# Gated retention and pooling block followed by a product-key expert layer

A Trainium2 kernel in raw Bass, and a series of changes to it. Each change is traced through the code, then its result is given.

Five engine programs run side by side and are ordered by counting semaphores alone. The tensor engine fills PSUM banks with projections; the scalar engine empties tiles counted by `act_full` and `act_emptied`, the vector engine those counted by `dve_full` and `dve_emptied`. For each of four heads, a scan of ten steps in two directions keeps its running state in `S`, with scores in banks 4 and 5, outputs in 2 and 3, and state increments in 6 and 7. The sync engine streams weights through two `ring` slots, loads each head's starting state and stores its new state. Twelve overlapped phases then prepare a chunk, take expert dot products for the one before and sum expert rows for the one before that.

## The inputs

The reference program's inputs, by name, type and shape:

~~~text
x_prompt: float32 [1, 256, 1024]
x_sample: float32 [1, 1024, 1024]
state_ret: float32 [1, 1, 2, 4, 128, 256]
c: float32 [1, 1024]
c_ctx: float32 [1024]
w_mod: float32 [1, 1024, 6144]
b_mod: float32 [1, 6144]
norm_g: float32 [1, 2, 1024]
w_in: float32 [1, 1024, 10240]
w_out: float32 [1, 1024, 1024]
gmlp_ws: float32 [1, 4, 128, 128]
gmlp_b: float32 [1, 4, 128]
gmlp_ln_g: float32 [1, 1024]
pool_w: float32 [1, 4, 256, 256]
pool_scale: float32 [1, 1024]
ret_decay: float32 [1, 2, 4]
peer_wq: float32 [1, 1024, 2048]
peer_subkeys: float32 [1, 8, 2, 128, 128]
peer_u: float32 [1, 16384, 1024]
peer_v: float32 [1, 16384, 1024]
final_norm_g: float32 [1024]
~~~

## The kernel

This version passes the check below. Parts that the changes do not touch are left out, as marked.

~~~python
from contextlib import ExitStack, contextmanager
import numpy as np
import concourse.bass as bass
from concourse import mybir
ALU = mybir.AluOpType
ACT = mybir.ActivationFunctionType
AX = mybir.AxisListType
F32 = mybir.dt.float32
U32 = mybir.dt.uint32
ds = bass.ds
P = 128
D = 1024
KD = D // P
CTX = 256
LAT = 1024
T = CTX + LAT
NC = T // P
CC = CTX // P
EPS = 1e-6
GRID_W = 64
WINDOWS = (2, 4, 8, 16)
G = len(WINDOWS)
GW = D // G
HEADS = 4
DK = 128
DV = 256
PH = 8
NK = 128
TOP = 16
SLOTS = 8
UW = 512
LOWEST = -3.0e38
U_MOD, U_A, U_HEAD, U_Z, U_POOL, U_GB, U_OUT = 0, 12, 18, 26, 28, 36, 38
T_HT = 0
T_A = T_HT + 24
T_C = T_A + 60
HEAD_TILES = 26
T_Z = T_C + HEADS * HEAD_TILES
T_POOL = T_Z + 20
T_GB = T_POOL + 20
T_BC = T_GB + 20
T_MT = T_BC + 16
T_END = T_MT + 24
D_MOD = 0
D_MIX = D_MOD + 12
D_PW = D_MIX + 20
D_OUT = D_PW + 20
D_END = D_OUT + 20
TMP_A = 0
TMP_C = TMP_A + 20
TMP_HEAD = 15
TMP_GB = TMP_C + HEADS * TMP_HEAD
SEGS = ((0, 2, 0), (2, 4, 1), (6, 4, 1))
def box_matrix(n, w):
    a, b = w // 2, w - 1 - w // 2
    at = np.arange(n)
    return ((at[:, None] >= at[None, :] - a) & (at[:, None] <= at[None, :] + b)).astype(np.float64)
def pool_constants():
    rows = LAT // GRID_W
    lat = np.zeros((G, 2, P, LAT // P, UW), np.float32)
    ctx = np.zeros((P, G, CC, CTX), np.float32)
    for g, w in enumerate(WINDOWS):
        r, c = box_matrix(rows, w), box_matrix(GRID_W, w)
        m = np.kron(r / r.sum(0), c / c.sum(0)) - np.eye(LAT)
        lat[g] = m.reshape(LAT // P, P, 2, UW).transpose(2, 1, 0, 3)
        m = box_matrix(CTX, w)
        m = m / m.sum(0) - np.eye(CTX)
        ctx[:, g] = m.reshape(CC, P, CTX).transpose(1, 0, 2)
    return lat.reshape(2 * G, P, KD * UW), ctx.reshape(P, G * CC * CTX)
def pool_sources(g, half):
    w = WINDOWS[g]
    a, b = w // 2, w - 1 - w // 2
    rows = LAT // GRID_W
    first, last = half * rows // 2 - a, (half + 1) * rows // 2 - 1 + b
    return range(max(first, 0) // 2, min(last, rows - 1) // 2 + 1)
class Steps:
    def __init__(self, eng, sem, gate):
        self.eng, self.sem, self.gate, self.base, self.n = eng, sem, gate, 0, 0
    def wait(self, sem, value):
        self.eng.wait_ge(sem, value)
        if not isinstance(value, int):
            self.eng.sem_inc(self.gate, 1)
    def step(self, ins):
        self.n += 1
        return ins.then_inc(self.sem, 1)
    def settle(self):
        self.wait(self.sem, self.base + self.n)
    def link(self, ins):
        self.step(ins)
        self.settle()
    @contextmanager
    def loop(self, trips, per_trip):
        base, n = self.base, self.n
        with self.eng.Fori(0, trips) as i:
            if per_trip:
                self.base = base + i * per_trip
            yield i
            assert self.n - n == per_trip, (self.n - n, per_trip)
        self.base, self.n = base, n + per_trip * trips
def build(nc, a):
    with ExitStack() as ctx:
        def sb(name, shape, dt=F32):
            return ctx.enter_context(nc.sbuf_tensor(name, shape, dt))
        def sem(name):
            return ctx.enter_context(nc.semaphore(name))
        HT0, RING0, GC0, A0, R0, AEND = 0, 10240, 18432, 20480, 30720, 43776
        arena = sb("arena", [P, AEND])
        def view(at, n, text=None, **kw):
            v = arena[:, at:at + n]
            return v.rearrange(text, **kw) if text else v
# ... lines 111 to 114 left out
        A = view(A0, NC * D, "p (c d) -> p c d", c=NC)
        Z = view(R0, NC * D, "p (c d) -> p c d", c=NC)
        PT = view(R0 + NC * D, 2 * T, "p (b t) -> p b t", b=2)
# ... lines 118 to 120 left out
        O = view(R0 + 2 * T + NC * DV, NC * 2 * DV, "p (c r d) -> p c r d", c=NC, r=2)
# ... lines 122 to 125 left out
        S = view(r1 + 768, 8 * DV, "p (g r b d) -> p g r b d", g=2, r=2, b=2)
# ... lines 127 to 173 left out
        def early(n):
            early_at[0] += n
            assert early_at[0] <= NC * P
            return late[:, early_at[0] - n:early_at[0]]
# ... lines 178 to 187 left out
        gch = early(2 * HEADS)
        colf = early(2)
        ssq = early(2 * NC)
        rms = early(2 * NC)
        rst = early(2 * NC)
        one = sb("one", [P, 12])
        rsum = sb("rsum", [P, 2, PH])
        ps = ctx.enter_context(nc.psum_tensor("ps", [P, 8, 512], F32))
        names = """in_x in_const ring_0 ring_1 in_gc in_mctx in_pw in_psc in_state in_xagain in_fg
            in_subk in_wq xo_in x1_stored state_out y_stored
            act_full act_emptied dve_full dve_emptied tmp_free
            silu_done mod_done x_squared x_ms x_std x_normed
            ln_var ln_std ln_done pool_consts decay_in lg_exp lg_u lg_ln lg_done rel_done exps_done
            mask_done gate_a_done s_init kt_full kd_done sc_full sm_done qd_done o_full o_done kv_full
            state_done o_ms o_std o_ready pt_ready diag_ready row_diag merged z_done
            x1_done bc_done credit idx_done u_free v_free v_diag act_done gelu_done ls_done exp_done
            w_done gsm_done vacc_full vacc_free y_ms y_std y_done h2_done h2_trans h2T_done h2_sq
            h2_ms h2_std qp_full qp_done qpT_full qpT_done sc2_full sc2_free staged
            pe_gate act_gate dve_gate pool_gate sp_gate act_step dve_step pool_step""".split()
        s = {n: sem(n) for n in names}
        u_in = [sem(f"u_in_{i}") for i in range(SLOTS)]
        v_in = [sem(f"v_in_{i}") for i in range(SLOTS)]
        x1_in = [sem(f"x1_in_{i}") for i in range(2)]
        ring_in = [s["ring_0"], s["ring_1"]]
        x1d = nc.dram_tensor("x1_scratch", [NC, P, D], F32, kind="Internal").ap()
        block = ctx.enter_context(nc.Block())
        def phases(eng_steps, phase, per_pair):
            for p in range(4):
                phase(p, p % 2, p // 2)
            with eng_steps.loop((NC - 4) // 2, per_pair) as m:
                for par in range(2):
                    phase(m * 2 + 4 + par, par, m + 2)
            for p in (NC, NC + 1):
                phase(p, p % 2, p // 2)
        def does(p):
            if not isinstance(p, int):
                return True, True, True
            return p < NC, 1 <= p <= NC, p >= 2
        @block.sync
        def _(sp):
            st = Steps(sp, s["sp_gate"], s["sp_gate"])
            for c in range(NC):
                sp.dma_start(A[:, c, :], a["x"][c]).then_inc(s["in_x"], 16)
            def unit(src, slot, used_by, count):
                if used_by is not None:
                    sp.wait_ge(s[used_by], count)
                sp.dma_start(ring[:, slot].rearrange("p k n -> p (k n)"), src).then_inc(ring_in[slot], 16)
# ... lines 235 to 241 left out
            with sp.Fori(0, 2) as i:
                for slot in range(2):
                    unit(a["wa"][i * 2 + 2 + slot], slot, "act_full", i * 20 + (T_A + 10 * (slot + 1)))
            with sp.Fori(0, HEADS) as h:
                for slot in range(2):
                    unit(a["whead"][h * 2 + slot], slot, "act_full",
                         h * HEAD_TILES + (T_C - (10, 0)[slot]))
                sp.wait_ge(s["act_full"], h * HEAD_TILES + T_C)
                sp.dma_start(gcb.rearrange("p k n -> p (k n)"), a["wgc"][h]).then_inc(s["in_gc"], 16)
                sp.wait_ge(s["state_done"], h * (2 * NC))
                sp.wait_ge(s["o_full"], h * (2 * NC))
                sp.wait_ge(s["dve_emptied"], D_PW)
                for r in range(2):
                    sp.dma_start(S[:, 1, r, 0, :], a["state"][r, h]).then_inc(s["in_state"], 16)
                sp.wait_ge(s["state_done"], h * (2 * NC) + 2 * CC)
                for r in range(2):
                    sp.dma_start(a["new_state"][r, h], S[:, 0, r, 0, :]).then_inc(s["state_out"], 16)
            sp.wait_ge(s["ln_done"], 1)
            sp.dma_start(rowbc[:, :], a["psc"]).then_inc(s["in_psc"], 16)
            unit(a["wz"][0], 0, "act_full", T_Z - 5)
# ... lines 262 to 267 left out
            for g in range(G):
                for half in range(2):
                    unit(a["mlat"][2 * g + half], half, "act_full",
                         T_POOL + 5 * (g - 1) + 3 + 2 * half if g else T_Z + 10 * (half + 1))
            for slot in range(2):
                unit(a["wgb"][slot], slot, "act_full", T_POOL + 5 * (G - 1) + 3 + 2 * slot)
            for slot in range(2):
                unit(a["wout"][slot], slot, "act_full", T_GB + 10 * (slot + 1))
            sp.wait_ge(s["dve_emptied"], D_OUT)
            sp.dma_start(subk, a["subk"]).then_inc(s["in_subk"], 16)
            sp.dma_start(rowbc[:, :], a["fg"]).then_inc(s["in_fg"], 16)
            sp.wait_ge(s["act_emptied"], T_END)
            for c in range(NC):
                sp.dma_start(A[:, c, :], a["x"][c]).then_inc(s["in_xagain"], 16)
            for c in range(NC):
                sp.wait_ge(s["x1_done"], NC + c + 1)
                sp.dma_start(x1d[c], A[:, c, :]).then_inc(s["x1_stored"], 16)
            sp.wait_ge(s["x1_stored"], 16 * NC)
            for k in range(KD):
                sp.dma_start(wq[:, k, :], a["wq"][k]).then_inc(s["in_wq"], 16)
            def phase(p, par, k):
                prep, dots, sums = does(p)
                if prep:
                    if not isinstance(p, int) or p >= 2:
                        sp.wait_ge(s["act_done"], p - 1)
                    sp.dma_start(h2[:, par, :], x1d[p]).then_inc(x1_in[par], 16)
                if sums:
                    sp.wait_ge(s["y_done"], p - 2)
                    sp.dma_start(xo, x1d[p - 2]).then_inc(s["xo_in"], 16)
                    sp.wait_ge(s["y_done"], p - 1)
                    sp.dma_start(a["y"][p - 2], yb).then_inc(s["y_stored"], 16)
            phases(st, phase, 0)
            sp.wait_ge(s["y_stored"], 16 * NC)
            sp.wait_ge(s["state_out"], 16 * 2 * HEADS)
        @block.gpsimd
        def _(pool):
# ... lines 304 to 346 left out
                        st.settle()
                        for j in range(TOP):
                            for side, chunk, table, slot, free, landed in tables:
                                st.wait(free, chunk * P + pair * (2 * TOP) + (odd * TOP + j + 1))
                                g.indirect_dma_start(
                                    out=slot[:, j % SLOTS, :], out_offset=None, in_=table,
                                    in_offset=bass.IndirectOffsetOnAxis(
                                        ap=stage[:, odd, side, j:j + 1], axis=0),
                                ).then_inc(landed[j % SLOTS], 16)
            def phase(p, par, k):
                _, dots, sums = does(p)
                tables = []
                if dots:
                    st.wait(s["idx_done"], (p - 1) * PH + PH)
                    tables.append((0, p - 1, a["peer_u"], uslot, s["u_free"], u_in))
                if sums:
                    tables.append((1, p - 2, a["peer_v"], vslot, s["v_free"], v_in))
                if tables:
                    gathers(p, tables)
            phases(st, phase, 2 * 2 * PH)
        @block.scalar
        def _(eng):
            st = Steps(eng, s["act_step"], s["act_gate"])
            A_ = nc.scalar.activation
            for dst, name in ((cond[:, :], "cond"), (bmod[:, :], "bmod"), (ng[:, :], "ng"),
                              (decay[:, :], "decay"), (rowbc[:, :], "lng"), (mix[:, :], "mix"),
                              (bsp[:, :], "bsp")):
                eng.dma_start(dst, a[name]).then_inc(s["in_const"], 16)
            eng.wait_ge(s["in_const"], 16 * 7)
            A_(scond.rearrange("p k j -> p (k j)"), cond[:, :], ACT.Silu).then_inc(s["silu_done"], 1)
            eng.wait_ge(s["decay_in"], 1)
            A_(lg[:, 1, :], lg[:, 0, :], ACT.Exp, scale=-1.0).then_inc(s["lg_exp"], 1)
            eng.wait_ge(s["lg_u"], 1)
            A_(lg[:, 3, :], lg[:, 2, :], ACT.Ln).then_inc(s["lg_ln"], 1)
            eng.wait_ge(s["lg_done"], 1)
            eng.wait_ge(s["pool_consts"], 1)
            for r in range(2):
                for h in range(HEADS):
# ... lines 385 to 391 left out
            eng.sem_inc(s["exps_done"], 1)
            eng.wait_ge(s["in_x"], 16 * NC)
            for c in range(NC):
                st.step(A_(Z[:, c, :], A[:, c, :], ACT.Square, accum_out=ssq[:, c:c + 1]))
            st.settle()
            eng.sem_inc(s["x_squared"], 1)
            eng.wait_ge(s["x_ms"], 1)
            A_(rms[:, 0:NC], rms[:, NC:2 * NC], ACT.Sqrt).then_inc(s["x_std"], 1)
            def full(t):
                st.wait(s["act_full"], t + 1)
            eng.wait_ge(s["mod_done"], 1)
            for k in range(KD):
                for n, (c0, cn, j) in enumerate(SEGS):
# ... lines 405 to 414 left out
            for j in range(2):
                for c in range(NC):
                    t = T_A + 20 + j * NC + c
                    full(t)
                    A_(A[:, c, j * UW:(j + 1) * UW], ps[:, t % 4, :],
                       ACT.Gelu_apprx_tanh).then_inc(s["act_emptied"], 1)
            eng.wait_ge(s["ln_var"], 1)
            A_(rms[:, 0:NC], rms[:, NC:2 * NC], ACT.Sqrt).then_inc(s["ln_std"], 1)
            def gates(t0, m0, units, func, drain=False):
                for n in range(units * NC):
                    full(t0 + n)
                    if isinstance(m0, int) and m0 + n < 4:
                        pass
                    elif drain and n < 4:
                        st.wait(s["tmp_free"], m0)
                    else:
                        st.wait(s["tmp_free"], m0 + n - 3)
                    bank = (t0 + n) % 4 if isinstance(t0, int) else None
                    A_(tmp[:, n % 4, :], ps[:, bank, :], func).then_inc(s["act_emptied"], 1)
            gates(T_A + 40, TMP_A, 2, ACT.Sigmoid)
            per_scan = NC * 2
            with st.loop(HEADS, 0) as h:
                base = h * HEAD_TILES + T_C
                eng.wait_ge(s["dve_emptied"], D_PW)
                st.wait(s["tmp_free"], h * TMP_HEAD + TMP_C)
                for n in range(6):
# ... lines 441 to 453 left out
                for it in range(NC):
# ... lines 455 to 461 left out
                    for r in range(2):
                        n = h * per_scan + (2 * it + r)
                        c = scan_chunk(it, r)
                        st.wait(s["o_full"], n + 1)
                        A_(O[:, c, r, :], ps[:, 2 + r, 0:DV], ACT.Copy)
                        A_(ps[:, 2 + r, 0:DV], ps[:, 2 + r, 0:DV], ACT.Square,
# ... lines 468 to 470 left out
                for n in range(15):
# ... lines 472 to 475 left out
                    A_(tmp[:, n % 4, :], ps[:, loc % 4, :],
                       ACT.Silu if n < 10 else ACT.Sigmoid).then_inc(s["act_emptied"], 1)
            eng.wait_ge(s["o_ready"], 1)
            eng.wait_ge(s["state_out"], 16 * 2 * HEADS)
            for n in range(20):
                full(T_Z + n)
# ... lines 482 to 497 left out
            for n in range(16):
                v, j, half = n // 4, (n // 2) % 2, n % 2
                full(T_BC + n)
                dst = gt1[:, j, half * UW:(half + 1) * UW] if v == 0 else \
                    bc[:, v - 1, j, half * UW:(half + 1) * UW]
                A_(dst, ps[:, n % 4, :], ACT.Copy).then_inc(s["act_emptied"], 1)
            for k in range(KD):
                for n, (c0, cn, _) in enumerate(SEGS):
                    t = T_MT + 3 * k + n
                    full(t)
                    A_(hT[:, k, c0 * P:(c0 + cn) * P], ps[:, t % 4, 0:cn * P],
                       ACT.Copy).then_inc(s["act_emptied"], 1)
            eng.wait_ge(s["dve_emptied"], D_END)
            def phase(p, par, k):
                prep, dots, sums = does(p)
                if prep:
                    st.wait(x1_in[par], (k + 1) * 16)
                    st.wait(s["h2_done"], p)
                    for half in range(2):
                        A_(ps[:, 6 + half, :], h2[:, par, half * UW:(half + 1) * UW], ACT.Square,
                           accum_out=one[:, half:half + 1]).then_inc(s["h2_sq"], 1)
                    st.wait(s["h2_ms"], p + 1)
                    A_(one[:, 3:4], one[:, 2:3], ACT.Sqrt).then_inc(s["h2_std"], 1)
                    for half in range(2):
                        st.wait(s["h2_trans"], p * 2 + (half + 1))
                        A_(h2T[:, 4 * half:4 * half + 4, :],
                           ps[:, 6 + half, :].rearrange("p (k t) -> p k t", k=4),
                           ACT.Copy).then_inc(s["h2T_done"], 1)
                if sums:
                    st.wait(s["w_done"], p - 1)
                def diags(hd, j0):
                    for j in range(j0, j0 + 8):
                        st.wait(s["v_free"], (p - 2) * P + hd * TOP + (j + 1))
                        A_(diag[:, j % SLOTS, :], ident[:, :], ACT.Copy,
                           scale=wgt[:, ds(hd * TOP + j, 1)]).then_inc(s["v_diag"], 1)
                if prep or sums:
                    with st.loop(PH, 0) as hd:
                        if sums:
                            diags(hd, 0)
                        if prep:
                            st.wait(s["qp_full"], p * PH + hd + 1)
                            A_(qp, ps[:, 2, 0:256], ACT.Copy).then_inc(s["qp_done"], 1)
                        if sums:
                            diags(hd, 8)
                        if prep:
                            st.wait(s["qpT_full"], p * PH + hd + 1)
                            A_(qpT.rearrange("p s t -> p (s t)"), ps[:, 3, 0:256],
                               ACT.Copy).then_inc(s["qpT_done"], 1)
                if dots:
                    st.wait(s["act_done"], p)
                    A_(gelud, act, ACT.Gelu_apprx_tanh).then_inc(s["gelu_done"], 1)
                if prep:
                    st.wait(s["ls_done"], p + 1)
                    A_(expd, expd, ACT.Exp).then_inc(s["exp_done"], 1)
                if sums:
                    st.wait(s["y_ms"], p - 1)
                    A_(one[:, 7:8], one[:, 6:7], ACT.Sqrt).then_inc(s["y_std"], 1)
            phases(st, phase, 0)
        @block.tensor
        def _(pe):
            st = Steps(pe, s["pe_gate"], s["pe_gate"])
            mm = nc.tensor.matmul
            def group(out, pairs):
                for n, (lhs, rhs) in enumerate(pairs):
                    last = mm(out, lhs, rhs, start=n == 0, stop=n == len(pairs) - 1)
                return last
            def unit_in(slot, pair):
                st.wait(ring_in[slot], (pair + 1) * 16)
            def act_tile(t, n=None, drain=False):
                if isinstance(t, int) and t < 4:
                    return
                st.wait(s["act_emptied"], t if drain else t - 3)
            def dve_tile(t):
                if isinstance(t, int) and t < 4:
                    return
                st.wait(s["dve_emptied"], t - 3)
            def transposed(src, t0):
                for k in range(KD):
                    for n, (c0, cn, _) in enumerate(SEGS):
                        t = t0 + 3 * k + n
                        act_tile(t)
                        for c in range(cn):
                            last = nc.tensor.transpose(ps[:, t % 4, c * P:(c + 1) * P],
                                                       src[:, c0 + c, k * P:(k + 1) * P], ident[:, :])
                        last.then_inc(s["act_full"], 1)
            def project(t0, pair, drain=False, dve=False):
                for slot in range(2):
                    unit_in(slot, pair)
                    for c in range(NC):
# ... lines 587 to 593 left out
                        last = group(ps[:, (4 if dve else 0) + n % 4, :],
                                     [(hT[:, k, c * P:(c + 1) * P], ring[:, slot, k, :])
                                      for k in range(KD)])
                        last.then_inc(s["dve_full" if dve else "act_full"], 1)
            pe.wait_ge(s["silu_done"], 1)
            for pair in range(6):
# ... lines 600 to 625 left out
            with st.loop(HEADS, 0) as h:
# ... lines 627 to 643 left out
                for it in range(NC):
                    for r in range(2):
                        n = sbase + (2 * it + r)
                        c = scan_chunk(it, r)
                        if it >= 1:
                            st.wait(s["kd_done"], n - 1)
                        nc.tensor.transpose(ps[:, r, 0:P], kT[:, c * P:(c + 1) * P],
                                            ident[:, :]).then_inc(s["kt_full"], 1)
                        if it >= 1:
                            st.wait(s["sm_done"], n - 1)
                        else:
                            st.wait(s["state_done"], sbase)
                        mm(ps[:, 4 + r, 0:P], kT[:, c * P:(c + 1) * P], qT[:, c * P:(c + 1) * P],
                           start=True, stop=True).then_inc(s["sc_full"], 1)
                    for r in range(2):
                        n = sbase + (2 * it + r)
                        c = scan_chunk(it, r)
                        seg = 0 if it < CC else 1
                        st.wait(s["sm_done"], n + 1)
                        st.wait(s["qd_done"], n + 1)
                        if it == 0:
# ... lines 665 to 667 left out
                        if it >= 1:
                            st.wait(s["state_done"], n - 1)
                            st.wait(s["o_done"], n - 1)
                        mm(ps[:, 2 + r, 0:DV], sm[:, r, :], vv[:, c, :], start=True, stop=False)
                        mm(ps[:, 2 + r, 0:DV], qd[:, r, :], S[:, seg, r, it % 2, :],
                           start=False, stop=True).then_inc(s["o_full"], 1)
                        st.wait(s["kd_done"], n + 1)
                        mm(ps[:, 6 + r, 0:DV], kd[:, r, :], vv[:, c, :],
                           start=True, stop=True).then_inc(s["kv_full"], 1)
                st.wait(s["kd_done"], sbase + 2 * NC)
                st.wait(s["o_done"], sbase + 2 * NC)
                unit_in(1, h + 9)
                for c in range(NC):
                    n = 11 + c
                    if c >= 4:
                        act_tile(base + n)
                    group(ps[:, n % 4, :], [(hT[:, k, c * P:(c + 1) * P], ring[:, 1, k, :])
                                            for k in range(KD)]).then_inc(s["act_full"], 1)
                st.wait(s["in_gc"], (h + 1) * 16)
                for n in range(21, 26):
                    act_tile(base + n)
# ... lines 689 to 695 left out
            pe.wait_ge(s["in_pw"], 16)
            pe.wait_ge(s["state_done"], HEADS * 2 * NC)
            for g in range(G):
                t = T_POOL + 5 * g
# ... lines 700 to 727 left out
                   stop=True).then_inc(s["act_full"], 1)
            pe.wait_ge(s["merged"], 1)
            transposed(A, T_MT)
            pe.wait_ge(s["act_emptied"], T_END)
            project(D_OUT, U_OUT // 2, dve=True)
            pe.sem_inc(s["v_free"], SLOTS)
            pe.wait_ge(s["in_wq"], 16 * KD)
            pe.wait_ge(s["in_subk"], 16)
            pe.wait_ge(s["dve_emptied"], D_END)
            def phase(p, par, k):
                prep, dots, sums = does(p)
                if sums:
                    st.wait(s["vacc_free"], p - 2)
                    for half in range(2):
                        mm(ps[:, half, :], ident[:, :], zeros[:, :], start=True, stop=False)
                if prep:
                    st.wait(s["h2_done"], p + 1)
                    st.wait(s["h2T_done"], p * 2)
                    for k in range(KD):
                        last = nc.tensor.transpose(ps[:, 6 + k // 4, (k % 4) * P:(k % 4 + 1) * P],
                                                   h2[:, par, k * P:(k + 1) * P], ident[:, :])
                        if k % 4 == 3:
                            last.then_inc(s["h2_trans"], 1)
                    st.wait(s["h2T_done"], p * 2 + 2)
                def sum_rows(hd, j0):
                    for j in range(j0, j0 + 8):
                        st.wait(v_in[j % SLOTS], ((p - 2) * (P // SLOTS) + hd * 2 + (j // SLOTS + 1)) * 16)
                        st.wait(s["v_diag"], (p - 2) * P + hd * TOP + (j + 1))
                        for half in range(2):
                            last = mm(ps[:, half, :], diag[:, j % SLOTS, :],
                                      vslot[:, j % SLOTS, half * UW:(half + 1) * UW],
                                      start=False, stop=False)
                        last.then_inc(s["v_free"], 1)
                if prep or sums:
                    with st.loop(PH // 2, 0) as pair:
                        for odd in range(2):
                            hd = pair * 2 + odd
                            n = p * PH + hd
                            if prep:
                                st.wait(s["qp_done"], n)
                                group(ps[:, 2, 0:256], [(h2T[:, k, :], wq[:, k, ds(hd * 256, 256)])
                                                        for k in range(KD)]).then_inc(s["qp_full"], 1)
                            if sums:
                                sum_rows(hd, 0)
                            if prep:
                                st.wait(s["qp_done"], n + 1)
                                st.wait(s["qpT_done"], n)
                                for side in range(2):
                                    last = nc.tensor.transpose(ps[:, 3, side * P:(side + 1) * P],
                                                               qp[:, side * P:(side + 1) * P], ident[:, :])
                                last.then_inc(s["qpT_full"], 1)
                            if sums:
                                sum_rows(hd, 8)
                            if prep:
                                st.wait(s["qpT_done"], n + 1)
                                st.wait(s["sc2_free"], n + 1)
                                for side in range(2):
                                    last = mm(ps[:, 4 + odd, side * NK:(side + 1) * NK], qpT[:, side, :],
                                              subk[:, ds(hd * 256 + side * NK, NK)], start=True, stop=True)
                                last.then_inc(s["sc2_full"], 1)
                if sums:
                    for half in range(2):
                        last = mm(ps[:, half, :], ident[:, :], zeros[:, :], start=False, stop=True)
                    last.then_inc(s["vacc_full"], 1)
            phases(st, phase, 0)
        @block.vector
        def _(dve):
            st = Steps(dve, s["dve_step"], s["dve_gate"])
            v = nc.vector
            def full(t):
                st.wait(s["dve_full"], t + 1)
# ... lines 799 to 869 left out
                        last = v.scalar_tensor_tensor(out=dst, in0=ps[:, 4 + t % 4, b * GW:(b + 1) * GW],
                                                      scalar=bsp[:, g:g + 1], in1=dst,
                                                      op0=ALU.add, op1=ALU.mult)
                    last.then_inc(s["dve_emptied"], 1)
            dve.wait_ge(s["dve_emptied"], D_PW)
            dve.wait_ge(s["mask_done"], 1)
            with st.loop(HEADS, 1 + NC + NC // 2) as h:
                base = h * HEAD_TILES + T_C
                sbase = h * (2 * NC)
                st.wait(s["state_out"], h * 32)
                for r in range(2):
                    last = v.memset(S[:, 0, r, 0, :], 0.0)
                last.then_inc(s["s_init"], 1)
                st.wait(s["act_emptied"], base + 6)
                for it in range(NC):
                    for r in range(2):
                        n = sbase + (2 * it + r)
                        c = scan_chunk(it, r)
                        if it >= 1:
                            st.wait(s["o_full"], n - 1)
                        at = ds(h + r * HEADS, 1)
                        v.tensor_tensor(qd[:, r, :], qT[:, c * P:(c + 1) * P],
# ... lines 892 to 897 left out
                    for r in range(2):
# ... lines 899 to 905 left out
                        else:
                            st.wait(s["state_done"], n - 1)
                        v.scalar_tensor_tensor(out=S[:, seg, r, (it + 1) % 2, :],
                                               in0=S[:, seg, r, it % 2, :],
                                               scalar=gch[:, ds(h + r * HEADS, 1)],
                                               in1=ps[:, 6 + r, 0:DV], op0=ALU.mult,
                                               op1=ALU.add).then_inc(s["state_done"], 1)
                st.wait(s["o_done"], sbase + 2 * NC)
                v.tensor_scalar(rms[:, :], ssq[:, :], 1.0 / DV, EPS, ALU.mult,
                                ALU.add).then_inc(s["o_ms"], 1)
# ... lines 916 to 928 left out
                    c = 2 * n
                    slot = (10 + n) % 4
                    st.wait(s["act_emptied"], base + (21 + n + 1))
                    dst = A[:, c:c + 2, ds(h * DV, DV)]
                    gate = tmp[:, slot, :].rearrange("p (c d) -> p c d", c=2)
                    v.tensor_tensor(O[:, c:c + 2, 0, :], O[:, c:c + 2, 0, :], gate,
                                    ALU.mult).then_inc(s["tmp_free"], 1)
                    st.wait(s["tmp_free"], h * TMP_HEAD + (TMP_C + 10 + n + 1))
                    st.step(v.tensor_tensor(dst, dst, O[:, c:c + 2, 0, :], ALU.add))
            st.settle()
            dve.sem_inc(s["o_ready"], 1)
            dve.wait_ge(s["in_psc"], 16)
            for g in range(G):
                for n in range(5):
                    t = D_PW + 5 * g + n
                    full(t)
                    scale = rowbc[:, g * GW:(g + 1) * GW].unsqueeze(1).to_broadcast([P, 2, GW])
                    v.tensor_tensor(Z[:, 2 * n:2 * n + 2, g * GW:(g + 1) * GW],
                                    ps[:, 4 + t % 4, :].rearrange("p (c d) -> p c d", c=2),
# ... lines 948 to 984 left out
            def top16(values, spare, out_v, out_i):
                st.link(v.max(out_v[:, 0:8], values))
                st.step(v.max_index(out_i[:, 0:8], out_v[:, 0:8], values))
                st.link(v.match_replace(spare, out_v[:, 0:8], values, LOWEST))
                st.link(v.max(out_v[:, 8:16], spare))
                st.link(v.max_index(out_i[:, 8:16], out_v[:, 8:16], spare))
            def dots_of(p, par, hd):
                for j in range(TOP):
                    st.wait(u_in[j % SLOTS], ((p - 1) * (P // SLOTS) + hd * 2 + (j // SLOTS + 1)) * 16)
                    row = uslot[:, j % SLOTS, :]
                    v.tensor_tensor_reduce(out=row, in0=row, in1=h2[:, 1 - par, :], scale=1.0, scalar=0.0,
                                           op0=ALU.mult, op1=ALU.add,
                                           accum_out=act16[:, j:j + 1]).then_inc(s["u_free"], 1)
                st.wait(s["u_free"], (p - 1) * P + hd * TOP + (SLOTS + TOP))
                st.link(v.tensor_copy(act[:, ds(hd * TOP, TOP)], act16[:, :]))
# ... lines 1000 to 1017 left out
                                            [P, 2, TOP, TOP]), ALU.is_equal))
                st.link(v.tensor_tensor(hot, hot, tf[:, :, :].unsqueeze(2).to_broadcast([P, 2, TOP, TOP]),
                                        ALU.mult))
                st.link(v.tensor_reduce(picked[:, :, :], hot, AX.X, ALU.add))
                v.scalar_tensor_tensor(out=idx[:, p, ds(hd * TOP, TOP)], in0=picked[:, 0, :],
                                       scalar=float(NK), in1=picked[:, 1, :], op0=ALU.mult,
                                       op1=ALU.add).then_inc(s["idx_done"], 1)
                st.wait(s["idx_done"], n + 1)
            OWN_PREP_FRONT, OWN_HEAD_PREP, OWN_HEAD_DOTS = 4, 3 * 5 + 2 + 1 + 2 + 1 + 3, 1
            def phase(p, par, k):
                prep, dots, sums = does(p)
                j = 1 if not isinstance(p, int) else (0 if p < CC else 1)
                if prep:
                    st.wait(s["h2_sq"], p * 2 + 2)
                    st.link(v.tensor_tensor(one[:, 8:9], one[:, 0:1], one[:, 1:2], ALU.add))
                    v.tensor_scalar(one[:, 2:3], one[:, 8:9], 1.0 / D, EPS, ALU.mult,
                                    ALU.add).then_inc(s["h2_ms"], 1)
                    st.wait(s["h2_std"], p + 1)
                    st.link(v.reciprocal(one[:, 9:10], one[:, 3:4]))
                    st.link(v.scalar_tensor_tensor(out=h2[:, par, :], in0=h2[:, par, :],
                                                   scalar=one[:, 9:10], in1=bc[:, 0, j, :],
                                                   op0=ALU.mult, op1=ALU.mult))
                    v.tensor_tensor(h2[:, par, :], h2[:, par, :], bc[:, 1, j, :],
                                    ALU.add).then_inc(s["h2_done"], 1)
                    st.wait(s["h2_done"], p + 1)
# ... lines 1043 to 1057 left out
                if sums:
                    jo = 1 if not isinstance(p, int) else (0 if p - 2 < CC else 1)
                    st.wait(s["y_stored"], (p - 2) * 16)
                    st.wait(s["vacc_full"], p - 1)
                    st.link(v.tensor_tensor(yb, ps[:, 0:2, :].rearrange("p b n -> p (b n)"),
# ... lines 1063 to 1078 left out
                if sums:
                    st.wait(s["xo_in"], (p - 1) * 16)
                    st.link(v.tensor_tensor(yb, yb, xo, ALU.add))
                    st.link(v.tensor_tensor_reduce(out=xo, in0=yb, in1=yb, scale=1.0, scalar=0.0,
# ... lines 1083 to 1090 left out
            HEAD_PREP = 3 * 5 + 2 + 1 + 2 + 1 + 3
            per_phase = 3 + PH * (HEAD_PREP + 1) + 1 + 3 + 3
            phases(st, phase, 2 * per_phase)
def scan_chunk(it, r):
    if it < CC:
        return it if r == 0 else CC - 1 - it
    return it if r == 0 else NC - 1 + CC - it
def units_of(w):
    n = w.shape[1] // UW
    return np.ascontiguousarray(w.reshape(KD, P, n, UW).transpose(2, 1, 0, 3)).reshape(n, P, KD * UW)
def columns_of(x):
    x = x.reshape(-1, x.shape[-1] // P, P)
    return np.ascontiguousarray(x.transpose(2, 0, 1)).reshape(P, -1)
def spread(x):
    return np.ascontiguousarray(np.broadcast_to(x.reshape(1, -1), (P, x.size)))
def kernel(x_prompt, x_sample, state_ret, c, c_ctx, w_mod, b_mod, norm_g, w_in, w_out,
# ... lines 1107 to 1154 left out
    for name, value in host.items():
        host[name] = np.ascontiguousarray(value)
        a[name] = nc.dram_tensor(f"in_{name}", value.shape, F32, kind="ExternalInput").ap()
    a["y"] = nc.dram_tensor("out_y", [NC, P, D], F32, kind="ExternalOutput").ap()
    a["new_state"] = nc.dram_tensor("out_state", [2, HEADS, DK, DV], F32, kind="ExternalOutput").ap()
# ... lines 1160 to 1166 left out
~~~

## The check

Each version is built for the chip and then run in the instruction-level simulator with its race detector on. The run must end, and the outputs must be finite and agree with the reference within bounds. A version can fail by a data race (a PSUM bank conflict among them), a semaphore race, a deadlock, NaN or inf, wrong values, a read of memory that it has not written, or a refusal by the build. The simulator fills memory that was never written with NaN and refuses most reads of bytes that still belong to an earlier tile.

## Change 1, to the kernel above

This one passes the check and is taken as given; a later change starts from it.

~~~diff
--- before.py
+++ after.py
@@ -248,8 +248,6 @@
                          h * HEAD_TILES + (T_C - (10, 0)[slot]))
                 sp.wait_ge(s["act_full"], h * HEAD_TILES + T_C)
                 sp.dma_start(gcb.rearrange("p k n -> p (k n)"), a["wgc"][h]).then_inc(s["in_gc"], 16)
-                sp.wait_ge(s["state_done"], h * (2 * NC))
-                sp.wait_ge(s["o_full"], h * (2 * NC))
                 sp.wait_ge(s["dve_emptied"], D_PW)
                 for r in range(2):
                     sp.dma_start(S[:, 1, r, 0, :], a["state"][r, h]).then_inc(s["in_state"], 16)
~~~

## Change 2, on top of change 1

~~~diff
--- before.py
+++ after.py
@@ -77,8 +77,11 @@
     def __init__(self, eng, sem, gate):
         self.eng, self.sem, self.gate, self.base, self.n = eng, sem, gate, 0, 0
     def wait(self, sem, value):
-        self.eng.wait_ge(sem, value)
-        if not isinstance(value, int):
+        if isinstance(value, int):
+            if value > 0:
+                self.eng.wait_ge(sem, value)
+        else:
+            self.eng.wait_ge(sem, value)
             self.eng.sem_inc(self.gate, 1)
     def step(self, ins):
         self.n += 1
@@ -649,8 +652,6 @@
                                             ident[:, :]).then_inc(s["kt_full"], 1)
                         if it >= 1:
                             st.wait(s["sm_done"], n - 1)
-                        else:
-                            st.wait(s["state_done"], sbase)
                         mm(ps[:, 4 + r, 0:P], kT[:, c * P:(c + 1) * P], qT[:, c * P:(c + 1) * P],
                            start=True, stop=True).then_inc(s["sc_full"], 1)
                     for r in range(2):
@@ -674,6 +675,7 @@
                            start=True, stop=True).then_inc(s["kv_full"], 1)
                 st.wait(s["kd_done"], sbase + 2 * NC)
                 st.wait(s["o_done"], sbase + 2 * NC)
+                st.wait(s["state_done"], sbase + 2 * NC)
                 unit_in(1, h + 9)
                 for c in range(NC):
                     n = 11 + c
@@ -762,7 +764,7 @@
                             hd = pair * 2 + odd
                             n = p * PH + hd
                             if prep:
-                                st.wait(s["qp_done"], n)
+                                st.wait(s["qp_done"], n + 1)
                                 group(ps[:, 2, 0:256], [(h2T[:, k, :], wq[:, k, ds(hd * 256, 256)])
                                                         for k in range(KD)]).then_inc(s["qp_full"], 1)
                             if sums:
~~~

`Steps.wait` skips constant values not above zero, the tensor engine's `state_done` wait moves from a head's first scores to its scan's end, and the `qp_done` wait before the `qp_full` group becomes `n + 1`. Two things are to be checked: whether `qp_done` can reach `n + 1` before that group runs, and whether the last `ps[:, 6 + r, 0:DV]` reads precede the next head's writes.

In phase 0, head 0 gives `n = p * PH + hd` the value 0, so the tensor engine meets `st.wait(s["qp_done"], n + 1)` with a threshold of 1. `hd` is built from a loop variable, so the value is not a constant and `Steps.wait` emits the wait. `qp_done` is raised by the scalar engine's `A_(qp, ps[:, 2, 0:256], ACT.Copy)`. That copy stands behind `st.wait(s["qp_full"], p * PH + hd + 1)`, here 1, and `qp_full` is raised by the very group that follows the tensor engine's wait.

Both counts are 0. The tensor engine waits for a copy, the copy waits for the group, and the group waits behind the tensor engine. Neither engine can move, so the run never ends.

The scan is not at fault. Each state update reads `in1=ps[:, 6 + r, 0:DV]` and adds 1 to `state_done`, twenty per head. The tensor engine awaits `sbase + 2 * NC` before it leaves a head, so the next head's `kv_full` matmuls come after those reads. The program gets through the heads and stops in phase 0.

Verdict: it deadlocks.

Result: the version deadlocked.

~~~text
DeadlockException: Deadlock detected!
simulate(): machine quiescent with 5 timeline(s) still parked — deadlock:
  Core 0: PE waits for ACT, ACT waits for PE.
  The program has branches, so an instruction said to be still to come may never run.
  Core 0: PE is stuck at I-8236 (EventSemaphore, just before kernel.py:563): qp_done (Sem184) is 0 and must be >= 1. ACT I-4294 (Activation, kernel.py:540) would add 1, but comes 1 instruction after I-4293, where ACT is stuck; 5 more instructions would add to it.
  Core 0: ACT is stuck at I-4293 (EventSemaphore, just before kernel.py:540): qp_full (Sem183) is 0 and must be >= 1. PE I-8294 (Matmult, kernel.py:563) would add 1, but comes 16 instructions after I-8236, where PE is stuck; 11 more instructions would add to it.
[cut]
~~~

## Change 3, to the kernel above

~~~diff
--- before.py
+++ after.py
@@ -651,8 +651,6 @@
                                             ident[:, :]).then_inc(s["kt_full"], 1)
                         if it >= 1:
                             st.wait(s["sm_done"], n - 1)
-                        else:
-                            st.wait(s["state_done"], sbase)
                         mm(ps[:, 4 + r, 0:P], kT[:, c * P:(c + 1) * P], qT[:, c * P:(c + 1) * P],
                            start=True, stop=True).then_inc(s["sc_full"], 1)
                     for r in range(2):
~~~

The tensor engine no longer waits for `state_done` to reach `sbase` before the first score matmuls of a head. Two things are to be checked: whether the previous head's last state update has read `ps[:, 6 + r, 0:DV]` before the `kv_full` matmul at `it == 0` overwrites it, and whether the previous head's last reads of `ps[:, 4 + r, 0:P]` are over before the new scores land.

A head's last state updates, at `it` 9, read banks 6 and 7 through `in1=ps[:, 6 + r, 0:DV]`. Later in the vector engine's program, in the next head, comes `v.tensor_tensor(qd[:, r, :], ...`. On the tensor engine the `kv_full` matmul at `it == 0` stands behind `st.wait(s["qd_done"], n + 1)`. There `n` is at least `sbase`, so the threshold is at least 20h + 1, one more than the twenty products of each earlier head. It takes the new head's first `qd`. The Trainium skill, page "PSUM — Partial Sum Buffer", says the VectorE queue is strict FIFO, and between the last updates and that product the vector engine has also waited for later operations of its own to complete, as in `st.wait(s["tmp_free"], h * TMP_HEAD + (TMP_C + 10 + n + 1))`. The old updates have therefore read their banks before that product starts.

In the previous head, at `it` 9 and `r` 1, the tensor engine passes `st.wait(s["sm_done"], n + 1)` with `n` equal to its `sbase` + 19, which is all twenty. Within a head the same semaphore at `n - 1` guards the rewriting of `ps[:, 4 + r, 0:P]`, so it counts the reads of banks 4 and 5. Those reads are over before the engine reaches the new head's scores. In head 0 the removed wait had the value 0 and ordered nothing.

Verdict: it passes the check.

Result: the version passed the check.

## Change 4, to the kernel above

~~~diff
--- before.py
+++ after.py
@@ -876,7 +876,6 @@
             with st.loop(HEADS, 1 + NC + NC // 2) as h:
                 base = h * HEAD_TILES + T_C
                 sbase = h * (2 * NC)
-                st.wait(s["state_out"], h * 32)
                 for r in range(2):
                     last = v.memset(S[:, 0, r, 0, :], 0.0)
                 last.then_inc(s["s_init"], 1)
@@ -935,6 +934,7 @@
                                     ALU.mult).then_inc(s["tmp_free"], 1)
                     st.wait(s["tmp_free"], h * TMP_HEAD + (TMP_C + 10 + n + 1))
                     st.step(v.tensor_tensor(dst, dst, O[:, c:c + 2, 0, :], ALU.add))
+                st.wait(s["state_out"], h * 32 + 32)
             st.settle()
             dve.sem_inc(s["o_ready"], 1)
             dve.wait_ge(s["in_psc"], 16)
~~~

The vector engine's `state_out` wait moves from the start of each head to its end, with its value raised by 32. Two things are to be checked: whether the sync engine can issue and finish both of a head's `state_out` stores without anything the vector engine does after the wait, and whether each `memset` of `S[:, 0, r, 0, :]` is ordered after the previous head's stores.

At its new wait the vector engine has issued all twenty state updates of head h, so `state_done` reaches 20h + 20. Before the head's stores, the sync engine awaits `state_done` at 20h and 20h + 4, `o_full` at 20h, `act_full` at no more than 26h + 84, and `dve_emptied` at `D_PW`. The `o_full` and `act_full` values belong to work before head h, which the tensor engine has finished before it feeds head h's scan. `D_PW` was awaited by the vector engine itself before its loop. Nothing the vector engine does after the wait is needed, so the two stores go out and add 32.

The stores read `S[:, 0, r, 0, :]`, last written at `it` 1 and next written by the following head's `memset`. That `memset` comes later in the same program than `st.wait(s["state_out"], h * 32 + 32)`. Head h + 1's stores need `state_done` at 20h + 24, which comes only after that `memset`. The count 32h + 32 is therefore the full sum of the stores of heads 0 to h, and all of them have read `S`. Head 0's removed wait had the value 0.

Verdict: it passes the check.

Result: the version passed the check.

## Change 5, on top of change 4

~~~diff
--- before.py
+++ after.py
@@ -248,8 +248,6 @@
                          h * HEAD_TILES + (T_C - (10, 0)[slot]))
                 sp.wait_ge(s["act_full"], h * HEAD_TILES + T_C)
                 sp.dma_start(gcb.rearrange("p k n -> p (k n)"), a["wgc"][h]).then_inc(s["in_gc"], 16)
-                sp.wait_ge(s["state_done"], h * (2 * NC))
-                sp.wait_ge(s["o_full"], h * (2 * NC))
                 sp.wait_ge(s["dve_emptied"], D_PW)
                 for r in range(2):
                     sp.dma_start(S[:, 1, r, 0, :], a["state"][r, h]).then_inc(s["in_state"], 16)
@@ -507,6 +505,8 @@
                     full(t)
                     A_(hT[:, k, c0 * P:(c0 + cn) * P], ps[:, t % 4, 0:cn * P],
                        ACT.Copy).then_inc(s["act_emptied"], 1)
+            eng.sem_inc(s["qp_done"], 1)
+            eng.sem_inc(s["qpT_done"], 1)
             eng.wait_ge(s["dve_emptied"], D_END)
             def phase(p, par, k):
                 prep, dots, sums = does(p)
@@ -651,8 +651,6 @@
                                             ident[:, :]).then_inc(s["kt_full"], 1)
                         if it >= 1:
                             st.wait(s["sm_done"], n - 1)
-                        else:
-                            st.wait(s["state_done"], sbase)
                         mm(ps[:, 4 + r, 0:P], kT[:, c * P:(c + 1) * P], qT[:, c * P:(c + 1) * P],
                            start=True, stop=True).then_inc(s["sc_full"], 1)
                     for r in range(2):
@@ -676,6 +674,7 @@
                            start=True, stop=True).then_inc(s["kv_full"], 1)
                 st.wait(s["kd_done"], sbase + 2 * NC)
                 st.wait(s["o_done"], sbase + 2 * NC)
+                st.wait(s["state_done"], sbase + 2 * NC)
                 unit_in(1, h + 9)
                 for c in range(NC):
                     n = 11 + c
@@ -764,14 +763,14 @@
                             hd = pair * 2 + odd
                             n = p * PH + hd
                             if prep:
-                                st.wait(s["qp_done"], n)
+                                st.wait(s["qp_done"], n + 1)
                                 group(ps[:, 2, 0:256], [(h2T[:, k, :], wq[:, k, ds(hd * 256, 256)])
                                                         for k in range(KD)]).then_inc(s["qp_full"], 1)
                             if sums:
                                 sum_rows(hd, 0)
                             if prep:
-                                st.wait(s["qp_done"], n + 1)
-                                st.wait(s["qpT_done"], n)
+                                st.wait(s["qp_done"], n + 2)
+                                st.wait(s["qpT_done"], n + 1)
                                 for side in range(2):
                                     last = nc.tensor.transpose(ps[:, 3, side * P:(side + 1) * P],
                                                                qp[:, side * P:(side + 1) * P], ident[:, :])
@@ -779,7 +778,7 @@
                             if sums:
                                 sum_rows(hd, 8)
                             if prep:
-                                st.wait(s["qpT_done"], n + 1)
+                                st.wait(s["qpT_done"], n + 2)
                                 st.wait(s["sc2_free"], n + 1)
                                 for side in range(2):
                                     last = mm(ps[:, 4 + odd, side * NK:(side + 1) * NK], qpT[:, side, :],
~~~

Two sync-engine waits before the state load go, the tensor engine's `state_done` wait moves to the scan's end, and `qp_done` and `qpT_done` start one higher, their tensor-engine waits raised to match. Two things are to be checked: whether every wait on `qp_done` and `qpT_done` still stands for the same `Copy`, and whether the previous head's accesses to `S[:, 1, r, 0, :]` precede its reload.

The scalar engine adds 1 to `qp_done` and `qpT_done` before its first phase, so a count of k stands for k - 1 copies. Before the `qp_full` group the wait `n + 1` stands for n copies, where `n` did before. Before the transposes `n + 2` stands for n + 1 copies out of bank 2, and `qpT_done` at `n + 1` for n copies out of bank 3. Before the scores `qpT_done` at `n + 2` stands for n + 1. At n = 0 the first threshold is 1, which the added increment meets, so the first group can start.

The reload waits for `act_full` at `h * HEAD_TILES + T_C`, which includes the last 15 tiles of head h - 1. The tensor engine issues these after `st.wait(s["state_done"], sbase + 2 * NC)`, so all twenty updates, the one into `S[:, 1, r, 0, :]` at `it` 9 included, are done. Its matmuls that read this state come earlier in its program, and the Trainium skill, page "TensorE: Matmul & The Clock Gate", says matmuls complete in program order. That same wait, passed one head earlier, also stands for the dropped `state_done` wait at `sbase`.

Verdict: it passes the check.

Result: the version passed the check.

## Change 6, on top of change 5

~~~diff
--- before.py
+++ after.py
@@ -77,8 +77,11 @@
     def __init__(self, eng, sem, gate):
         self.eng, self.sem, self.gate, self.base, self.n = eng, sem, gate, 0, 0
     def wait(self, sem, value):
-        self.eng.wait_ge(sem, value)
-        if not isinstance(value, int):
+        if isinstance(value, int):
+            if value > 0:
+                self.eng.wait_ge(sem, value)
+        else:
+            self.eng.wait_ge(sem, value)
             self.eng.sem_inc(self.gate, 1)
     def step(self, ins):
         self.n += 1
@@ -763,7 +766,7 @@
                             hd = pair * 2 + odd
                             n = p * PH + hd
                             if prep:
-                                st.wait(s["qp_done"], n + 1)
+                                st.wait(s["qp_done"], n)
                                 group(ps[:, 2, 0:256], [(h2T[:, k, :], wq[:, k, ds(hd * 256, 256)])
                                                         for k in range(KD)]).then_inc(s["qp_full"], 1)
                             if sums:
~~~

`Steps.wait` now skips constant values not above zero, and the tensor engine's `qp_done` wait before the `qp_full` group goes from `n + 1` to `n`. Two things are to be checked: whether the previous head's `Copy` out of `ps[:, 2, 0:256]` is ordered before the group that overwrites it, and whether every wait that `Steps.wait` skips is one that orders nothing.

`qp_done` starts at 1 through `eng.sem_inc(s["qp_done"], 1)`, so the new threshold `n` before the group stands for only n - 1 copies. The tensor engine has already passed a stronger wait, though. In the head before, whose index is n - 1, it met `st.wait(s["qp_done"], n + 2)` ahead of its transposes, which comes to n + 1 in the present head's `n`. That stands for n copies, the previous head's copy out of `ps[:, 2, 0:256]` among them. The index runs on from head 7 of one phase to head 0 of the next, so this holds there too. For n = 0 there is no earlier head, and `pe.wait_ge(s["act_emptied"], T_END)` has seen every earlier tile emptied from bank 2.

The skipped waits have constant values not above 0, such as `st.wait(s["h2_done"], p)` and `st.wait(s["h2T_done"], p * 2)` in phase 0, or `st.wait(s["vacc_free"], p - 2)` in phase 2. A count begins at 0 and is only added to, so such a wait is true on arrival and orders nothing. Values that come from a loop variable are still awaited and still add 1 to the gate.

Verdict: it passes the check.

Result: the version passed the check.
